# A change to a kernel

A Trainium2 kernel in Tile. Each change is traced through the code before it is run; then its result is given, and at the end why.

## The inputs

From the reference program:

~~~python
D_MODEL = 1024
BATCH = 1
SEQ = 1024
DEPTH = 1
N_MIXERS = 4
RMS_EPS = 1e-6
N_MOD = 6
SB_HEADS = 16
SB_HEAD_DIM = D_MODEL // SB_HEADS
SB_QBLOCK = 128
GLA_HEADS = 4
GLA_DK = D_MODEL // (2 * GLA_HEADS)
GLA_DV = D_MODEL // GLA_HEADS
GLA_GATE_RANK = 16
GLA_GATE_TAU = 16.0
GLA_CHUNK = 64
GLA_IN = 2 * GLA_HEADS * GLA_DK + 2 * GLA_HEADS * GLA_DV + GLA_GATE_RANK
CONV_WIDTH = 3
DIL_PATTERNS = ((128, 1), (512, 4), (2048, 16))
DIL_GROUPS = len(DIL_PATTERNS)
DIL_HEADS = 8
DIL_HEAD_DIM = 64
DIL_QBLOCK = 128
MOE_GROUPS = 4
MOE_PER_GROUP = 8
MOE_EXPERTS = MOE_GROUPS * MOE_PER_GROUP
MOE_TOPK = 2
MOE_D_FF = D_MODEL // 2
MOE_BLOCK = 128
N_SB = (DEPTH + 3) // N_MIXERS
N_GLA = (DEPTH + 2) // N_MIXERS
N_CONV = (DEPTH + 1) // N_MIXERS
N_DIL = DEPTH // N_MIXERS
kernel_name = "hybrid_sb_gla_conv_dilated_hmoe"
_drawn_inputs = setup_inputs
def setup_inputs(seed: int = 0) -> dict:
    key = jax.random.key(seed)
    keys = jax.random.split(key, 26)
    D = D_MODEL
    def nrm(i, shape, scale):
        return jax.random.normal(keys[i], shape, jnp.float32) * scale
    sb_w = SB_HEADS * SB_HEAD_DIM
    gla_dqk = GLA_HEADS * GLA_DK
    gla_dv = GLA_HEADS * GLA_DV
    dil_w = DIL_HEADS * DIL_HEAD_DIM
    return {
        "x": nrm(0, (BATCH, SEQ, D), 1.0),
        "c": nrm(1, (BATCH, D), 1.0),
        "ada_w": nrm(2, (DEPTH, D, N_MOD * D), 0.5 * D ** -0.5),
        "ada_b": nrm(3, (DEPTH, N_MOD * D), 0.01),
        "norm_g": 1.0 + nrm(4, (DEPTH, 2, D), 0.02),
        "final_g": 1.0 + nrm(5, (D,), 0.02),
        "sb_w_in": nrm(6, (N_SB, D, 3 * sb_w), D ** -0.5),
        "sb_w_out": nrm(7, (N_SB, sb_w, D), sb_w ** -0.5),
        "gla_w_in": nrm(8, (N_GLA, D, GLA_IN), D ** -0.5),
        "gla_w_gate_up": nrm(9, (N_GLA, GLA_GATE_RANK, gla_dqk), GLA_GATE_RANK ** -0.5),
        "gla_b_gate": nrm(10, (N_GLA, gla_dqk), 0.01),
        "gla_norm_g": 1.0 + nrm(11, (N_GLA, GLA_DV), 0.02),
        "gla_w_out": nrm(12, (N_GLA, gla_dv, D), gla_dv ** -0.5),
        "conv_w_in": nrm(13, (N_CONV, D, 3 * D), D ** -0.5),
        "conv_w": nrm(14, (N_CONV, CONV_WIDTH, D), CONV_WIDTH ** -0.5),
        "conv_b": nrm(15, (N_CONV, D), 0.01),
        "conv_w_out": nrm(16, (N_CONV, D, D), D ** -0.5),
        "dil_w_in": nrm(17, (N_DIL, D, DIL_GROUPS * 3 * dil_w), D ** -0.5),
        "dil_w_out": nrm(18, (N_DIL, dil_w, D), dil_w ** -0.5),
        "moe_w_grp": nrm(19, (DEPTH, D, MOE_GROUPS), D ** -0.5),
        "moe_b_grp": nrm(20, (DEPTH, MOE_GROUPS), 0.01),
        "moe_w_exp": nrm(21, (DEPTH, D, MOE_EXPERTS), D ** -0.5),
        "moe_b_exp": nrm(22, (DEPTH, MOE_EXPERTS), 0.01),
        "moe_w_gate": nrm(23, (DEPTH, MOE_EXPERTS, D, MOE_D_FF), D ** -0.5),
        "moe_w_up": nrm(24, (DEPTH, MOE_EXPERTS, D, MOE_D_FF), D ** -0.5),
        "moe_w_down": nrm(25, (DEPTH, MOE_EXPERTS, MOE_D_FF, D), MOE_D_FF ** -0.5),
    }
def setup_inputs(seed=0):
    import zlib
    import numpy as np
    out = dict(_drawn_inputs(seed))
    spreads = {}
    factors = {'ada_b': 4.209, 'norm_g': 5.038, 'final_g': 2.696, 'moe_b_grp': 8.0, 'moe_b_exp': 8.0}
    for name, (base, spread) in spreads.items():
        noise = np.random.default_rng([zlib.crc32(name.encode()), seed]).standard_normal(out[name].shape)
        drawn = base * np.exp(spread * noise) if base else spread * noise
        out[name] = __import__('jax').numpy.asarray(drawn.astype(out[name].dtype))
    for name, factor in factors.items():
        out[name] = (out[name] * factor).astype(out[name].dtype)
    return out
~~~

## The kernel

This version passes the check below. Parts that the changes do not touch are left out, as marked.

~~~python
import collections
import functools
import itertools
from contextlib import ExitStack
import concourse.bass as bass
import concourse.tile as tile
from concourse import mybir
from concourse.masks import make_identity
from concourse._compat import with_exitstack
F32 = mybir.dt.float32
F32R = mybir.dt.float32r
BF16 = mybir.dt.bfloat16
I32 = mybir.dt.int32
U32 = mybir.dt.uint32
AF = mybir.ActivationFunctionType
ALU = mybir.AluOpType
PSUM = bass.MemoryType.PSUM
DRAM = bass.MemoryType.DRAM
P = 128
D = 1024
T = 1024
NT = T // P
ND = D // P
H = 16
NP = H // 2
E = 32
FF = 512
NF = FF // P
EPS = 1e-6
NBLK = 46
RO = 6
LFIRST = 14
RM = 4
SLEAD = 2
BGLAG = 4
BG0, BG1, BGP, BGD = 64, 8, 4, 1
HT1 = 10
NADA = 6
AD0, AD1 = 3, 2
WQAT = (-3, 1)
WOAT = 84
OOB = 1 << 20
NEG = -1e30
def dap(ap, offset, pattern):
    return bass.AP(tensor=ap.tensor, offset=ap.offset + offset, ap=pattern)
@with_exitstack
def decoder_layer(ctx, tc, x, c, ada_w, ada_b, norm_g, final_g, w_in, w_out, w_grp, b_grp,
                  w_exp, b_exp, w_gate, w_up, w_down, out, dbg=None):
    nc = tc.nc
    AX = mybir.AxisListType.X
    ctx.enter_context(tc.manual_schedule())
    const = ctx.enter_context(tc.tile_pool(name="const", bufs=1))
    big = ctx.enter_context(tc.tile_pool(name="big", bufs=1))
    dram = ctx.enter_context(tc.tile_pool(name="dram", bufs=1, space=DRAM))
    ps = ctx.enter_context(tc.tile_pool(name="ps", bufs=1, space=PSUM))
    sm = ctx.enter_context(tc.tile_pool(name="sm", bufs=1))
    actx = ExitStack()
    sma = actx.enter_context(tc.tile_pool(name="sma", bufs=1))
    cnt = [0]
    turn = {}
    free_b = collections.deque((big, f"b{i}") for i in range(NBLK))
    free_m = collections.deque((ps, f"m{i}") for i in range(4))
    free_z = collections.deque((ps, f"z{i}") for i in range(2))
    held = {}
    def take(slots, shape, dt, nm):
        cnt[0] += 1
        if not slots:
            raise RuntimeError(f"no slot for {nm}: " + str(collections.Counter(v[3] for v in held.values() if v[1] is slots)))
        pool, tag = slots.popleft()
        t = pool.tile(list(shape), dt, tag=tag, name=f"{nm}{cnt[0]}")
        held[id(t)] = (t, slots, (pool, tag), nm)
        return t
    def free(*tiles):
        for t in tiles:
            _, slots, tag, _ = held.pop(id(t))
            slots.append(tag)
    def blk(shape=(P, 1024), dt=F32, nm="b"):
        return take(free_b, shape, dt, nm)
    def pm(shape=(P, 512), nm="pm"):
        return take(free_m, shape, F32, nm)
    def pz(nm="z"):
        return take(free_z, [P, 2, 512], F32, nm)
    def small(shape, dt=F32, nm="s", bufs=2, pool=sm):
        cnt[0] += 1
        k = turn[nm] = turn.get(nm, -1) + 1
        return pool.tile(list(shape), dt, tag=f"{nm}_{k % bufs}", name=f"{nm}{cnt[0]}", bufs=1)
    def mm3(pt, lh, ll, rh, rl, start, stop):
        nc.tensor.matmul(pt, lh, rh, start=start, stop=False)
        nc.tensor.matmul(pt, lh, rl, start=False, stop=False)
        nc.tensor.matmul(pt, ll, rh, start=False, stop=stop)
    def split(raw, hi_eng="s", lo_eng="v", keep=False):
        shape = list(raw.shape)
        hi, lo = blk(shape, F32R, nm="hi"), blk(shape, F32R, nm="lo")
        if hi_eng == "s":
            nc.scalar.copy(hi, raw)
        else:
            nc.vector.tensor_copy(hi, raw)
        (nc.vector if lo_eng == "v" else nc.gpsimd).tensor_tensor(lo, raw, hi, op=ALU.subtract)
        if not keep:
            free(raw)
        return hi, lo
    ident = const.tile([P, P], F32, name="ident")
    make_identity(nc, ident)
    ones = const.tile([P, 1], F32, name="ones")
    nc.vector.memset(ones, 1.0)
    epsc = const.tile([P, 1], F32, name="epsc")
    nc.vector.memset(epsc, EPS)
    mhalf = const.tile([P, 1], F32, name="mhalf")
    nc.vector.memset(mhalf, -0.5)
    o_d = dram.tile([D, T], F32, name="o_d")
    mod_d = dram.tile([1, 4096], F32, name="mod_d")
    h2_d = dram.tile([T, D], F32, name="h2_d")
    x1_d = dram.tile([T, D], F32, name="x1_d")
    y2_d = dram.tile([2 * T, D], F32, name="y2_d")
    rows = blk((72, P), nm="rows")
    nc.scalar.dma_start(rows[64:72, :], dap(c, 0, [[P, ND], [1, P]]))
    nc.scalar.dma_start(rows[0:48, :], dap(ada_b, 0, [[P, 48], [1, P]]))
    nc.scalar.dma_start(rows[48:64, :], dap(norm_g, 0, [[P, 16], [1, P]]))
    def rms_stats(xt):
        junk = blk(nm="junk")
        ss = small([P, 1], nm="ss")
        nc.scalar.activation(junk, xt, AF.Square, accum_out=ss)
        free(junk)
        ms = small([P, 1], nm="ms")
        nc.vector.tensor_scalar(ms, ss, 1.0 / D, EPS, op0=ALU.mult, op1=ALU.add)
        rstd = small([P, 1], nm="rstd", bufs=8)
        nc.gpsimd.tensor_tensor(rstd, ms, mhalf, op=ALU.pow)
        return rstd
    xh = {}
    def load_xh(half):
        for t in range(half * 4, half * 4 + 4):
            xh[t] = blk(nm="x")
            nc.sync.dma_start(xh[t], x[0, t * P:(t + 1) * P, :])
    def norm_x(half):
        ts = range(half * 4, half * 4 + 4)
        rst = [rms_stats(xh[t]) for t in ts]
        for t, r in zip(ts, rst):
            nc.scalar.activation(xh[t], xh[t], AF.Copy, scale=r)
    def load_v(cc):
        raws = []
        for j in range(2):
            r = blk((P, 4, 256), nm="wv")
            nc.sync.dma_start(r, dap(w_in, 4 * j * P * 3072 + 2048 + cc * 256,
                                     [[3072, P], [P * 3072, 4], [1, 256]]))
            raws.append(r)
        return raws
    def load_qk(hp, which):
        r = blk((P, ND, P), nm="wq")
        nc.sync.dma_start(r, dap(w_in, which * 1024 + hp * P, [[3072, P], [P * 3072, ND], [1, P]]))
        return r
    load_xh(0)
    wv_raw = load_v(0)
    pt = pm()
    nc.tensor.transpose(pt[:, :72], rows, ident[:72, :72])
    cols = const.tile([P, 72], F32, name="cols")
    nc.scalar.copy(cols, pt[:, :72])
    free(pt, rows)
    csig = const.tile([P, ND], F32, name="csig")
    nc.scalar.activation(csig, cols[:, 64:72], AF.Sigmoid)
    nc.vector.tensor_tensor(csig, csig, cols[:, 64:72], op=ALU.mult)
    bias_c = cols[:, 0:48]
    ng_c = cols[:, 48:64]
    norm_x(0)
    wv0 = [split(r, lo_eng="g", keep=True) for r in wv_raw]
    hTh = [blk(dt=F32R, nm="hTh") for _ in range(ND)]
    hTl = [blk(dt=F32R, nm="hTl") for _ in range(ND)]
    htp = {}
    def ht_transpose(half, d, pt=None):
        own = pt is None
        if own:
            pt = pm()
        for j in range(4):
            nc.tensor.transpose(pt[:, j * P:(j + 1) * P], xh[half * 4 + j][:, d * P:(d + 1) * P], ident)
        htp[half, d] = (pt, own)
    TT = {}
    def ht_evac(half, d):
        pt, own = htp.pop((half, d))
        sl = slice(half * 512, half * 512 + 512)
        if d % 2 == 0:
            TT[half, d // 2] = blk((P, 2, 512), nm="tt")
        tt = TT[half, d // 2][:, d % 2, :]
        nc.scalar.activation(hTh[d][:, sl], pt, AF.Copy, scale=s1c[:, d:d + 1])
        if d in (2, 4, 6):
            nc.scalar.activation(tt, pt, AF.Copy, scale=s1c[:, d:d + 1])
        else:
            nc.vector.tensor_scalar(tt, pt, s1c[:, d:d + 1], None, op0=ALU.mult)
        if own:
            free(pt)
        (nc.gpsimd if d in (1, 3, 5) else nc.vector).tensor_tensor(hTl[d][:, sl], tt, hTh[d][:, sl], op=ALU.subtract)
        if d == ND - 1:
            free(*[xh.pop(half * 4 + j) for j in range(4)])
    def ht_shift(half, d):
        sl = slice(half * 512, half * 512 + 512)
        tt = TT[half, d // 2][:, d % 2, :]
        nc.scalar.activation(hTh[d][:, sl], tt, AF.Identity, bias=sh1c[:, d:d + 1])
        nc.vector.scalar_tensor_tensor(hTl[d][:, sl], tt, sh1c[:, d:d + 1], hTh[d][:, sl],
                                       op0=ALU.add, op1=ALU.subtract)
        if d % 2:
            free(TT.pop((half, d // 2)))
    zt = [pz(), pz()]
    for d in range(7):
        ht_transpose(0, d, zt[d // 2][:, d % 2, :] if d < 4 else None)
    mod1 = const.tile([P, 16], F32, name="mod1")
    s1c = const.tile([P, ND], F32, name="s1c")
    sh1c = mod1[:, 0:8]
    ADA = {}
    def ada_load(s, k):
        ADA[s, k] = a = blk(nm="ada")
        nc.sync.dma_start(a, dap(ada_w, k * P * 6144 + s * 1024, [[6144, P], [1, 1024]]))
    def ada_sum(s, k):
        a = ADA.pop((s, k))
        if k == 0:
            ADA[s] = blk(nm="acc")
            nc.vector.tensor_scalar(ADA[s], a, csig[:, 0:1], None, op0=ALU.mult)
        else:
            nc.vector.scalar_tensor_tensor(ADA[s], a, csig[:, k:k + 1], ADA[s], op0=ALU.mult, op1=ALU.add)
        free(a)
    def ada_cols(s):
        acc = ADA.pop(s)
        pt = pm()
        for m in range(8):
            nc.tensor.matmul(pt[:, m:m + 1], acc[:, m * P:(m + 1) * P], ones, start=True, stop=True)
        free(acc)
        cs = slice(8 * s, 8 * s + 8)
        nc.vector.tensor_tensor(mod1[:, cs], pt[:, 0:8], bias_c[:, cs], op=ALU.add)
        free(pt)
    for k in range(ND):
        ada_load(1, k)
        ada_sum(1, k)
    ada_cols(1)
    nc.vector.scalar_tensor_tensor(s1c, mod1[:, 8:16], 1.0, ng_c[:, 0:8], op0=ALU.add, op1=ALU.mult)
    load_xh(1)
    for k in range(NADA):
        ada_load(0, k)
    for d in range(ND):
        ht_evac(0, d)
        if d == 1:
            ht_transpose(0, ND - 1, zt[0][:, 0, :])
    free(*zt)
    norm_x(1)
    def v_shift():
        acc, onesm = blk((P, 256), nm="va"), blk((P, P), nm="on")
        nc.gpsimd.memset(onesm, 1.0)
        for k in range(ND):
            w = wv_raw[k // 4][:, k % 4, :]
            if k == 0:
                nc.vector.tensor_scalar(acc, w, sh1c[:, 0:1], None, op0=ALU.mult)
            else:
                nc.vector.scalar_tensor_tensor(acc, w, sh1c[:, k:k + 1], acc, op0=ALU.mult, op1=ALU.add)
        free(*wv_raw)
        pt = pm()
        nc.tensor.matmul(pt[:, 0:256], onesm, acc, start=True, stop=True)
        free(acc, onesm)
        for v in VP[0]:
            nc.vector.tensor_tensor(v, v, pt[:, None, 0:256].to_broadcast([P, 4, 256]), op=ALU.add)
        free(pt)
    VP = {}
    def v_tile(cc, t):
        if t % 4 == 0:
            VP.setdefault(cc, []).append(blk((P, 4, 256), nm="v"))
        pt = pm()
        ts = slice(t * P, (t + 1) * P)
        for d in range(ND):
            h, l = WV[cc][d // 4]
            mm3(pt[:, 0:256], hTh[d][:, ts], hTl[d][:, ts], h[:, d % 4, :], l[:, d % 4, :],
                d == 0, d == ND - 1)
            if d % 2 and d < ND - 1:
                yield
        nc.vector.tensor_copy(VP[cc][t // 4][:, t % 4, :], pt[:, 0:256])
        free(pt)
        if t == NT - 1:
            for w in WV.pop(cc):
                free(*w)
        yield
    def vproj(cc):
        return itertools.chain(*[v_tile(cc, t) for t in range(NT)])
    QK = {}
    def qk_half(hp, which, half):
        if half == 0:
            QK.setdefault(hp, []).extend(blk(dt=F32R, nm="qk") for _ in range(2))
        hi, lo = QK[hp][2 * which:2 * which + 2]
        wh, wl = WQ[hp, which]
        sl = slice(half * 512, half * 512 + 512)
        pt = pm()
        for d in range(ND):
            mm3(pt, wh[:, d, :], wl[:, d, :], hTh[d][:, sl], hTl[d][:, sl], d == 0, d == ND - 1)
            if d < ND - 1:
                yield
        nc.scalar.copy(hi[:, sl], pt)
        nc.vector.tensor_tensor(lo[:, sl], pt, hi[:, sl], op=ALU.subtract)
        free(pt)
        if half == 1:
            free(*WQ.pop((hp, which)))
        yield
    def proj(hp):
        return itertools.chain(*[qk_half(hp, which, half) for which in range(2) for half in range(2)])
    acc2 = {}
    rowq = []
    wait = [0]
    def ada2():
        todo = [(q, j) for q in range(8) for j in range(4)]
        raws = {}
        def load(n):
            if n < len(todo):
                q, j = todo[n]
                raws[n] = a = blk((P, 2, 512), nm="ad2")
                nc.sync.dma_start(a, dap(ada_w, 2 * j * P * 6144 + 2048 + q * 512,
                                         [[6144, P], [P * 6144, 2], [1, 512]]))
        for n in range(BGD):
            load(n)
        for n, (q, j) in enumerate(todo):
            load(n + BGD)
            if q % 2 == 0 and j == 0:
                acc2[q // 2] = blk((P, 2, 512), nm="acc2")
            ac = acc2[q // 2][:, q % 2, :]
            a = raws.pop(n)
            for k in (2 * j, 2 * j + 1):
                if k == 0:
                    nc.vector.tensor_scalar(ac, a[:, 0, :], csig[:, 0:1], None, op0=ALU.mult)
                else:
                    nc.vector.scalar_tensor_tensor(ac, a[:, k % 2, :], csig[:, k:k + 1], ac,
                                                   op0=ALU.mult, op1=ALU.add)
            free(a)
            if j == 3:
                rowq.append(q)
            yield
    def ada2_row(q):
        pt = pm()
        nc.tensor.matmul(pt[0:1, :], ones, acc2[q // 2][:, q % 2, :], start=True, stop=True)
        mr = blk((1, 512), nm="mr")
        nc.sync.dma_start(mr, dap(ada_b, 2048 + q * 512, [[512, 1], [1, 512]]))
        nc.vector.tensor_tensor(mr, pt[0:1, :], mr, op=ALU.add)
        free(pt)
        nc.gpsimd.dma_start(mod_d[0:1, q * 512:(q + 1) * 512], mr)
        free(mr)
        if q % 2:
            free(acc2.pop(q // 2))
    def bg_step():
        advance(bg, 1)
        if rowq:
            wait[0] += 1
            if wait[0] >= BGLAG:
                wait[0] = 0
                ada2_row(rowq.pop(0))
    def advance(g, n):
        for _ in range(n):
            if next(g, "end") == "end":
                return
    def run_all(g):
        for _ in g:
            pass
    AU = {}
    AT = {}
    carry = {}
    def s_unit(hp, i, cch):
        qh, ql, kh, kl = QK[hp]
        n = min(512, (i + 1) * P - cch * 512)
        diag = cch == i // 4
        z = pz()
        qs = slice(i * P, (i + 1) * P)
        ks = slice(cch * 512, cch * 512 + n)
        for n_, (a, b) in enumerate(((qh, kh), (qh, kl), (ql, kh))):
            for h in range(2):
                hs = slice(64 * h, 64 * h + 64)
                nc.tensor.matmul(z[:, h, :n], a[hs, qs], b[hs, ks], start=n_ == 0, stop=n_ == 2)
        p = blk((P, 2, 512), nm="p")
        s = small([P, 2, 513], nm="S", bufs=3, pool=sma)
        nc.scalar.activation(s[:, :, :n], z[:, :, :n], AF.Sigmoid, scale=-0.125)
        nc.scalar.activation(p[:, :, :n], z[:, :, :n], AF.Sigmoid, scale=0.125)
        if diag:
            for t, f in ((s, 1.0), (p, 0.0)):
                nc.gpsimd.affine_select(t[:, :, n - P:n], t[:, :, n - P:n], pattern=[[0, 2], [-1, P]],
                                        compare_op=ALU.is_gt, fill=f, base=0, channel_multiplier=1)
            nc.gpsimd.memset(s[:, :, n:n + 1], 1.0)
        else:
            CP[hp, i, cch] = carry[hp]
        free(z)
        SU.append((hp, i, cch, p, s, n))
        carry[hp] = s
    SU = []
    CP = {}
    def s_scan():
        if not SU:
            return
        hp, i, cch, p, s, n = SU.pop(0)
        if (hp, i, cch) in CP:
            nc.vector.tensor_copy(s[:, :, n:n + 1], CP.pop((hp, i, cch))[:, :, 0:1])
        for h in range(2):
            r = s[:, h, 0:n][:, ::-1]
            nc.vector.tensor_tensor_scan(r, r, r, s[:, h, n:n + 1], op0=ALU.mult, op1=ALU.bypass)
        nc.vector.tensor_tensor(p[:, :, :n], p[:, :, :n], s[:, :, 1:n + 1], op=ALU.mult)
        AU[hp, i, cch] = p
    def t_micro(hp, i):
# ... lines 394 to 398 left out
        def one(p, h, cch, nj):
            pt = pm((P, 4, P))
            for j in range(nj):
                nc.tensor.transpose(pt[:, j, :], p[:, h, j * P:(j + 1) * P], ident)
            nc.scalar.copy(at[h][cch][:, 0:nj, qo:qo + P], pt[:, 0:nj, :])
            free(pt)
            if h == 1:
                free(p)
        ops = []
        for cch in range(i // 4 + 1):
            p = AU.pop((hp, i, cch))
            for h in range(2):
                ops.append(functools.partial(one, p, h, cch, min(4, i + 1 - cch * 4)))
        return ops
    def av_micro(hp, g):
        vt = VP[hp // 2]
        vo = (hp % 2) * P
        nj = 2 * g + 2
        box = []
        def one(j0):
            at = AT[hp, g]
            if j0 == 0:
                box.append(pm())
            pa = box[0]
            for j in (j0, j0 + 1):
                q0 = P if j == nj - 1 else 0
                for h in range(2):
                    nc.tensor.matmul(pa[64 * h:64 * h + 64, q0:256],
                                     vt[j // 4][:, j % 4, vo + 64 * h:vo + 64 * h + 64],
                                     at[h][j // 4][:, j % 4, q0:256], start=j == 0, stop=j == nj - 1)
# ... lines 429 to 440 left out
    NU = len(units)
    pend = []
    def due(n_):
        ops = []
        for item in [q for q in pend if q[0] <= n_]:
            pend.remove(item)
            ops += item[1](*item[2:])
        return ops
    def weave(ops, fill, nf):
        advance(fill, nf)
        for op in ops:
            op()
# ... lines 453 to 459 left out
    WQ, WV, LQ, LV = {}, {0: wv0}, {}, {}
    def weights(n_):
        for d, at, fn in ((2, wq_at, lambda k: LQ.__setitem__(k, load_qk(*k))),
                          (0, wq_at, lambda k: WQ.__setitem__(k, split(LQ.pop(k)))),
                          (2, wv_at, lambda k: LV.__setitem__(k, load_v(k))),
                          (0, wv_at, lambda k: WV.__setitem__(k, [split(r) for r in LV.pop(k)]))):
            k = at.get(n_ + d)
            if k is not None:
                fn(k)
    wo_raw, wo = {}, []
    def load_wo(d):
        if d < ND:
            wo_raw[d] = r = blk(nm="wor")
            nc.sync.dma_start(r, w_out[0, d * P:(d + 1) * P, :])
    def load_o(t):
        r = blk((P, ND, P), nm="or")
        nc.sync.dma_start(r, o_d[:, t * P:(t + 1) * P].rearrange("(d p) q -> p d q", p=P))
        return r
    def mod_row(i, nm):
        b = blk(nm=nm)
        nc.sync.dma_start(b, mod_d[0:1, i * 1024:(i + 1) * 1024].to_broadcast([P, 1024]))
        return b
    def load_x(t):
        xt = blk(nm="xr")
        nc.sync.dma_start(xt, x[0, t * P:(t + 1) * P, :])
        return xt
    OR, XR, OT, ROW = {}, {}, {}, {}
    wr = const.tile([P, ND, 40], F32, name="wr")
# ... lines 488 to 490 left out
    br = const.tile([P, 40], F32, name="br")
# ... lines 492 to 494 left out
    io128 = const.tile([P, P], F32, name="io128")
    nc.gpsimd.iota(io128, pattern=[[1, P]], base=0, channel_multiplier=0, allow_small_or_imprecise_dtypes=True)
    iogrp = const.tile([P, 32], F32, name="iogrp")
    nc.gpsimd.iota(iogrp, pattern=[[1, 4], [0, 8]], base=0, channel_multiplier=0, allow_small_or_imprecise_dtypes=True)
    tokv = const.tile([P, 2, NT], F32, name="tokv")
    nc.gpsimd.iota(tokv, pattern=[[1024, 2], [P, NT]], base=-OOB, channel_multiplier=1,
                   allow_small_or_imprecise_dtypes=True)
    tri = const.tile([P, P], BF16, name="tri")
# ... lines 503 to 505 left out
    onesb = const.tile([P, P], BF16, name="onesb")
    nc.vector.memset(onesb, 1.0)
    macc0 = const.tile([P, 32], BF16, name="macc0")
    nc.vector.memset(macc0, 0.0)
    mcum = [macc0]
    posall = const.tile([P, 2 * NT], F32, name="posall")
    cb = const.tile([P, 40], F32, name="cb")
    def rows_load():
        g1r, sh2r, s2r = (mod_row(i, nm) for i, nm in enumerate(("g1r", "sh2r", "s2r")))
        ngr = blk(nm="ngr")
        nc.sync.dma_start(ngr, dap(norm_g, 1024, [[0, P], [1, 1024]]))
        nc.vector.scalar_tensor_tensor(s2r, s2r, 1.0, ngr, op0=ALU.add, op1=ALU.mult)
        free(ngr)
        ROW.update(g1=g1r, sh2=sh2r, s2=s2r)
    H2 = {}
    ST = {}
    def l_transpose(t, src, q):
        if q == 0:
            ST[t] = blk((P, ND, P), nm="sT")
        pt = pm((P, 4, P))
        for j in range(4):
            nc.tensor.transpose(pt[:, j, :], src[:, (4 * q + j) * P:(4 * q + j + 1) * P], ident)
        nc.scalar.copy(ST[t][:, 4 * q:4 * q + 4, :], pt)
        free(pt)
    def l_mm(t):
        sT = ST.pop(t)
        pl = pm()
        for d in range(ND):
            nc.tensor.matmul(pl[:, 0:40], sT[:, d, :], wr[:, d, :], start=d == 0, stop=d == ND - 1)
        free(sT)
        return pl
    def o_unit(t):
# ... lines 538 to 543 left out
        ss = small([P, 2], nm="ss2")
        z = [pz(), pz()]
        def post(nh):
            ns = slice(nh * 512, nh * 512 + 512)
            nc.vector.tensor_tensor(x1[:, ns], z[nh][:, 0, :], ROW["g1"][:, ns], op=ALU.mult)
            free(z[nh])
            nc.vector.tensor_tensor(x1[:, ns], x1[:, ns], xt[:, ns], op=ALU.add)
            nc.scalar.activation(xt[:, ns], x1[:, ns], AF.Square, accum_out=ss[:, nh:nh + 1])
            nc.vector.tensor_tensor(u[:, ns], x1[:, ns], ROW["s2"][:, ns], op=ALU.mult)
            H2[t] = (u, None)
        for n in range(2 * ND):
# ... lines 555 to 561 left out
            if n < 2 * ND - 1:
                yield
        nc.gpsimd.dma_start(x1_d[ts, :], x1)
        if dbg == "x1":
            nc.sync.dma_start(out[0, ts, :], x1)
        free(*osp)
        free(xt, x1)
        ms = small([P, 1], nm="ms")
        nc.vector.tensor_tensor(ms, ss[:, 0:1], ss[:, 1:2], op=ALU.add)
        nc.vector.tensor_scalar(ms, ms, 1.0 / D, EPS, op0=ALU.mult, op1=ALU.add)
        rstd = small([P, 1], nm="rstd2", bufs=3)
        nc.gpsimd.tensor_tensor(rstd, ms, mhalf, op=ALU.pow)
        H2[t] = (u, rstd)
        yield
    def h2_unit(t):
        u, rstd = H2[t]
        h2 = blk(nm="h2")
        if t < NT - 1:
            nc.vector.scalar_tensor_tensor(h2, u, rstd, ROW["sh2"], op0=ALU.mult, op1=ALU.add)
        else:
            nc.scalar.activation(h2, u, AF.Copy, scale=rstd)
            nc.gpsimd.tensor_tensor(h2, h2, ROW["sh2"], op=ALU.add)
        nc.gpsimd.dma_start(h2_d[t * P:(t + 1) * P, :], h2)
        if dbg == "h2":
            nc.sync.dma_start(out[0, t * P:(t + 1) * P, :], h2)
        free(h2)
    def r_logits(t):
        u, rstd = H2.pop(t)
        pl = l_mm(t)
        free(u)
        H2[t] = (pl, rstd)
    def top8(src, n, nm):
        m = small([P, 8], nm=nm + "m")
        nc.vector.max(m, src)
        i = small([P, 8], U32, nm=nm + "i")
        nc.vector.max_index(i, m, src)
        f = small([P, n], nm=nm + "f")
        nc.vector.tensor_copy(f, i[:, 0:n])
        return m, f
    def r_pick(t):
        pl, rstd = H2.pop(t)
        L = small([P, 40], nm="L")
        nc.vector.scalar_tensor_tensor(L, pl[:, 0:40], rstd, cb, op0=ALU.mult, op1=ALU.add)
        free(pl)
        gm, gf = top8(L[:, 0:8], 1, "g")
        inl = small([P, 32], nm="inl")
        nc.vector.tensor_scalar(inl, iogrp, gf, NEG, op0=ALU.not_equal, op1=ALU.mult)
        nc.vector.tensor_tensor(inl, inl, L[:, 8:40], op=ALU.add)
        em, ef = top8(inl, 2, "e")
        Mf = [small([P, 32], nm="M1", bufs=3), small([P, 32], nm="M2", bufs=3)]
        for k in range(2):
            nc.vector.tensor_scalar(Mf[k], io128[:, 0:32], ef[:, k:k + 1], None, op0=ALU.is_equal)
        Mb = small([P, 32], BF16, nm="Mb", bufs=3)
        nc.vector.tensor_tensor(Mb, Mf[0], Mf[1], op=ALU.add)
        df = small([P, 4], nm="df")
        nc.vector.tensor_scalar(df, L[:, 0:4], gm[:, 0:1], None, op0=ALU.subtract)
        e1, e2 = small([P, 4], nm="e1"), small([P, 4], nm="e2")
        nc.scalar.activation(e1, df, AF.Sigmoid)
        nc.scalar.activation(e2, df, AF.Sigmoid, scale=-1.0)
        dm = small([P, 1], nm="dm")
        nc.vector.tensor_tensor(dm, em[:, 0:1], em[:, 1:2], op=ALU.subtract)
        gt = small([P, 2], nm="gt")
        nc.scalar.activation(gt[:, 0:1], dm, AF.Sigmoid)
        nc.scalar.activation(gt[:, 1:2], dm, AF.Sigmoid, scale=-1.0)
        for k in range(2):
            nc.vector.tensor_scalar(vals[:, 2 * t + k, 0, :], Mf[k], tokv[:, k, t:t + 1], None, op0=ALU.mult)
        mprev = mcum[-1]
        mnext = small([P, 32], BF16, nm="macc", bufs=4)
        nc.vector.tensor_tensor(mnext, mprev, Mb, op=ALU.add)
        mcum.append(mnext)
        nc.vector.reciprocal(e2, e2)
        den = small([P, 1], nm="den")
# ... lines 634 to 639 left out
    def r_pos(t):
        Mb, mprev, Mf = H2.pop(t)
        pp = pm()
        nc.tensor.matmul(pp[:, 0:32], tri, Mb, start=True, stop=False)
        nc.tensor.matmul(pp[:, 0:32], onesb, mprev, start=False, stop=True)
        H2[t] = (pp, Mf)
    def r_slot(t):
        pp, Mf = H2.pop(t)
        oh = []
        for k in range(2):
# ... lines 650 to 653 left out
            ohs = small([P, P], nm="ohs", bufs=3)
            nc.vector.tensor_scalar(ohs, io128, posall[:, tk:tk + 1], None, op0=ALU.is_equal)
            oh.append(ohs)
        free(pp)
        H2[t] = oh
    def r_table(t):
        for k, ohs in enumerate(H2.pop(t)):
            tk = 2 * t + k
            nc.tensor.matmul(tblp[:, 0:64], ohs, vals[:, tk].rearrange("p a e -> p (a e)"),
                             start=tk == 0, stop=tk == 2 * NT - 1)
    MU = []
    for e in range(E + 1):
# ... lines 666 to 669 left out
    RAW = {}
    SPL = {}
    def m_load(n):
        if n >= len(MU):
            return
        kind, e, q = MU[n]
        rs = []
        for j in range(2):
            if kind == "gu":
                r = blk((P, 2, 512), nm="wr")
                nc.sync.dma_start(r, (w_gate, w_up)[j][0, e, q * 256:(q + 1) * 256, :].rearrange(
                    "(p k) f -> p k f", p=P))
            else:
                r = blk(nm="wr")
                nc.sync.dma_start(r, w_down[0, e, (q + j) * P:(q + j + 1) * P, :])
            rs.append(r)
        RAW[n] = rs
    nload = [0]
    def m_fill(reserve, upto=LFIRST):
        while len(free_b) - 2 >= reserve and nload[0] < min(upto, len(MU)):
            m_load(nload[0])
            nload[0] += 1
    def m_split(n):
        if n >= len(MU):
            return
        rs = RAW.pop(n)
        SPL[n] = [split(r, lo_eng="g" if (n % 6 == 1 and j == 1) else "v") for j, r in enumerate(rs)]
    def o_stream():
        for t in range(NT):
            for k, _ in enumerate(o_unit(t)):
                if k == 5 and t + 1 < NT:
                    OT[t + 1] = split(OR.pop(t + 1), lo_eng="g")
                elif k == 6 and t + 1 < NT:
                    XR[t + 1] = load_x(t + 1)
                elif k == 12 and t + 2 < NT:
                    OR[t + 2] = load_o(t + 2)
                if t == 0:
                    if k in (2, 4):
                        l_transpose("sh2", ROW["sh2"], k // 2 - 1)
                    elif k == 6:
                        pl = l_mm("sh2")
                        nc.vector.tensor_tensor(cb, pl[:, 0:40], br, op=ALU.add)
                        free(pl)
                else:
                    if k == 2:
                        h2_unit(t - 1)
                    elif k == 4:
                        l_transpose(t - 1, H2[t - 1][0], 1)
                    elif k == 7:
                        r_logits(t - 1)
                    elif k == 8:
                        r_pick(t - 1)
                    if t == NT - 1 and k == 14:
                        r_pos(t - 1)
                        r_slot(t - 1)
                if t >= 2:
                    if k == 1:
                        r_pos(t - 2)
                        r_slot(t - 2)
                    elif k == 5:
                        r_table(t - 2)
                if k == 13:
                    l_transpose(t, H2[t][0], 0)
                if k == 15:
                    m_fill(RO)
                yield
    first = itertools.chain(*[v_tile(0, t) for t in range(NT)],
                            *[qk_half(0, w, half) for half in range(2) for w in range(2)])
    bg = ada2()
    wq0 = []
    for n_, _ in enumerate(first):
        if HT1 <= n_ < HT1 + ND:
            ht_transpose(1, n_ - HT1)
            ht_evac(1, n_ - HT1)
        k, r = divmod(n_ - AD0, AD1)
        if r == 0 and 0 <= k < ND:
            ada_sum(0, k)
            if k + NADA < ND:
                ada_load(0, k + NADA)
            elif k + NADA < ND + 2:
                wq0.append(load_qk(0, k + NADA - ND))
            if k == ND - 1:
                ada_cols(0)
                for d in range(ND):
                    ht_shift(0, d)
                for w in range(2):
                    WQ[0, w] = split(wq0[w])
        if n_ == 4 * NT + 1:
            v_shift()
        if 4 * NT + 2 <= n_ < 4 * NT + 2 + ND:
            ht_shift(1, n_ - 4 * NT - 2)
        if n_ >= BG0 and n_ % BG1 == 0:
            bg_step()
        if n_ >= 32 and n_ % 4 == 3:
            weights((n_ - 67) // 4)
    vgen = None
    n_ = 0
    for hp in range(NP):
        fill = []
        steps = 0
        if hp + 1 < NP:
            fill.append(proj(hp + 1))
            steps += 32
        if hp % 2 == 0 and hp + 2 < NP:
            vgen = vproj(hp // 2 + 1)
        if vgen is not None:
            fill.append(itertools.islice(vgen, 16) if hp % 2 == 0 else vgen)
            steps += 17
        fill = itertools.chain(*fill)
        for u, (i, cch) in enumerate(units):
            weights(n_)
            d = n_ - WOAT
            if -2 <= d < ND - 2:
                load_wo(d + 2)
            if 0 <= d < ND:
                wo.append(split(wo_raw.pop(d), lo_eng="gv"[d % 2]))
            if hp == NP - 1:
                if u == 6:
                    OR[0] = load_o(0)
                if u == 10:
                    OT[0] = split(OR.pop(0))
                    rows_load()
                if u == 11:
                    OR[1] = load_o(1)
                    XR[0] = load_x(0)
            s_unit(hp, i, cch)
            if u == NU - 1:
                free(*QK.pop(hp))
            weave(due(n_), fill, steps * (u + 1) // NU - steps * u // NU)
            s_scan()
            if hp < BGP:
                bg_step()
            if cch == 0:
                pend.append((n_ + 3, t_micro, hp, i))
                if i % 2 == 1:
                    pend.append((n_ + 4, av_micro, hp, i // 2))
            n_ += 1
        run_all(fill)
        if hp == NP - 2:
            free(*hTh, *hTl)
    vals = blk((P, 2 * NT, 2, 32), nm="vals")
    tblp = pm(nm="tblp")
    ost = o_stream()
    for k in range(n_, n_ + 6):
        weave(due(k), ost if dbg != "o" else iter(()), 4)
    actx.close()
    more = ctx.enter_context(tc.tile_pool(name="more", bufs=1))
    free_b.extend((more, f"c{i}") for i in range(3))
    if dbg == "o":
        for t in range(8):
            tmp = blk()
            nc.sync.dma_start(tmp, o_d[t * P:(t + 1) * P, :])
            nc.sync.dma_start(out[0, t * P:(t + 1) * P, :], tmp)
        return
    run_all(ost)
    t = NT - 1
    m_fill(0)
    l_transpose(t, H2[t][0], 1)
# ... lines 828 to 835 left out
    if dbg in ("x1", "h2"):
        return
    def tables(src, n, nm):
        wrap = small([P, n], nm=nm + "w", bufs=1, pool=more)
        nc.vector.tensor_scalar(wrap, src[:, 0, :], 1024.0 - OOB, -1024.0, op0=ALU.is_ge, op1=ALU.mult)
        gi = small([P, n], I32, nm=nm + "gi", bufs=1, pool=more)
        nc.vector.scalar_tensor_tensor(gi, src[:, 0, :], float(OOB), wrap, op0=ALU.add, op1=ALU.add)
        si = small([P, n], I32, nm=nm + "si", bufs=1, pool=more)
        nc.vector.tensor_scalar(si, src[:, 0, :], float(OOB), None, op0=ALU.add)
        gate = small([P, n], nm=nm + "g", bufs=1, pool=more)
        nc.vector.tensor_copy(gate, src[:, 1, :])
        return gate, si, gi
    xgs = [blk(nm="xg") for i in range(3)]
    for g in xgs:
        nc.gpsimd.memset(g, 0.0)
    ysr = [blk(nm="ys") for i in range(2)]
    gate, sidx, gidx = tables(tblp[:, 0:64].rearrange("p (a e) -> p a e", a=2), 32, "tb")
    free(tblp)
    def gather(xg, idx):
        nc.gpsimd.indirect_dma_start(out=xg[:, :], out_offset=None, in_=h2_d[:, :],
                                     in_offset=bass.IndirectOffsetOnAxis(ap=idx, axis=0),
                                     bounds_check=T - 1, oob_is_err=False)
    scat = []
    def scatter(ys, idx):
        s = nc.gpsimd.indirect_dma_start(out=y2_d[:, :], out_offset=bass.IndirectOffsetOnAxis(ap=idx, axis=0),
                                         in_=ys[:, :], in_offset=None, bounds_check=2 * T - 1, oob_is_err=False)
        for o in scat:
            tc.declare_no_dep(s.ins, o.ins, reason="each token row of a choice belongs to one expert")
        scat.append(s)
    XT = {}
    GU = {}
    HH = {}
    def x_chunk(xg, c):
        k0 = c // 2 * 256 + c % 2
        return xg[:, k0:k0 + 255:2]
    def xt_unit(e):
        xg = xgs[e % 3]
        h, l = blk((P, ND, P), F32R, nm="xTh"), blk((P, ND, P), F32R, nm="xTl")
        for q in range(2):
            pt = pm((P, 4, P))
            for j in range(4):
                nc.tensor.transpose(pt[:, j, :], x_chunk(xg, 4 * q + j), ident)
            sl = slice(4 * q, 4 * q + 4)
            nc.scalar.copy(h[:, sl, :], pt)
            nc.vector.tensor_tensor(l[:, sl, :], pt, h[:, sl, :], op=ALU.subtract)
            free(pt)
        XT[e] = (h, l)
    def gu_mm(n, e, q):
# ... lines 884 to 888 left out
        for k2 in range(2):
            k = 2 * q + k2
            for s in range(2):
                nc.tensor.matmul(gu[:, s, :], xh_[:, k, :], sp[s][0][:, k2, :], start=k == 0, stop=False)
            for s in range(2):
                nc.tensor.matmul(gu[:, s, :], xh_[:, k, :], sp[s][1][:, k2, :], start=False, stop=False)
            for s in range(2):
                nc.tensor.matmul(gu[:, s, :], xl_[:, k, :], sp[s][0][:, k2, :], start=False, stop=k == ND - 1)
        for s in sp:
            free(*s)
    def act_unit(e):
        gu = GU.pop(e)
        free(*XT.pop(e))
        sg = blk((P, 512), nm="sg")
        nc.scalar.activation(sg, gu[:, 0, :], AF.Sigmoid)
        nc.vector.tensor_tensor(sg, sg, gu[:, 0, :], op=ALU.mult)
        nc.vector.tensor_tensor(sg, sg, gu[:, 1, :], op=ALU.mult)
        free(gu)
        HH[e] = sg
    def ht_unit(e):
        hh = HH.pop(e)
        pt = pm((P, 4, P))
        for j in range(4):
            nc.tensor.transpose(pt[:, j, :], hh[:, j * P:(j + 1) * P], ident)
        free(hh)
        hhl = blk((P, 2, 4, P), F32R, nm="hhl")
        hth, htl = hhl[:, 0], hhl[:, 1]
        nc.scalar.copy(hth, pt)
        nc.vector.tensor_tensor(htl, pt, hth, op=ALU.subtract)
        free(pt)
        HH[e] = hhl
    def dn_mm(n, e, f0):
        if f0 == 0:
            GU["y", e] = [pm(), pm()]
        py = GU["y", e]
        hth, htl = HH[e][:, 0], HH[e][:, 1]
        sp = SPL.pop(n)
        for j in range(2):
            f = f0 + j
            for a, b in ((hth, 0), (hth, 1), (htl, 0)):
                for nh in range(2):
                    ns = slice(nh * 512, nh * 512 + 512)
                    nc.tensor.matmul(py[nh], a[:, f, :], sp[j][b][:, ns],
                                     start=f == 0 and a is hth and b == 0, stop=f == NF - 1 and a is htl)
        for s in sp:
            free(*s)
    g2r = mod_row(3, "g2r")
    def y_unit(e):
        py = GU.pop(("y", e))
        free(HH.pop(e))
        ys = ysr[e % 2]
        for nh in range(2):
            nc.scalar.activation(ys[:, nh * 512:nh * 512 + 512], py[nh], AF.Copy, scale=gate[:, e:e + 1])
        free(*py)
        (nc.vector if e == E - 1 else nc.gpsimd).tensor_tensor(ys, ys, g2r, op=ALU.mult)
        scatter(ys, sidx[:, e:e + 1])
# ... lines 945 to 968 left out
        nc.vector.tensor_scalar(xb, xb, 1.0, float(P), op0=ALU.add, op1=ALU.mult)
# ... lines 970 to 1073 left out
    FX = {}
    def f_load(t):
        ya, yb = blk(nm="ya"), blk(nm="yb")
        nc.sync.dma_start(ya, y2_d[t * P:(t + 1) * P, :])
        nc.sync.dma_start(yb, y2_d[T + t * P:T + (t + 1) * P, :])
        FX[t] = (ya, yb)
# ... lines 1080 to 1084 left out
        ss = small([P, 1], nm="ss", bufs=3, pool=more)
        nc.scalar.activation(yb, x1, AF.Square, accum_out=ss)
        ms = small([P, 1], nm="fms", bufs=3, pool=more)
        nc.scalar.activation(ms, ss, AF.Identity, scale=1.0 / D, bias=epsc)
        rstd = small([P, 1], nm="frstd", bufs=3, pool=more)
        nc.gpsimd.tensor_tensor(rstd, ms, mhalf, op=ALU.pow)
        free(ya, yb)
        FX[t] = rstd
    def f_out(t):
        x1 = x1s[t]
        nc.vector.scalar_tensor_tensor(x1, x1, FX.pop(t), fgr, op0=ALU.mult, op1=ALU.mult)
        nc.scalar.dma_start(out[0, t * P:(t + 1) * P, :], x1)
# ... lines 1097 to 1105 left out
_INS = ["x", "c", "ada_w", "ada_b", "norm_g", "final_g", "sb_w_in", "sb_w_out", "moe_w_grp", "moe_b_grp",
        "moe_w_exp", "moe_b_exp", "moe_w_gate", "moe_w_up", "moe_w_down"]
def kernel(**inputs):
# ... lines 1109 to 1115 left out
    for name in _INS:
        a = _np.ascontiguousarray(inputs[name])
        arrays[f"in_{name}_dram"] = a
        args.append(nc.dram_tensor(f"in_{name}_dram", a.shape, _mybir.dt.from_np(a.dtype), kind="ExternalInput").ap())
    args.append(nc.dram_tensor("out_0_dram", (1, T, D), F32, kind="ExternalOutput").ap())
# ... lines 1121 to 1125 left out
~~~

## The check

Each version is built for the chip and then run in the instruction-level simulator with its race detector on. The run must end, and the outputs must be finite and agree with the reference within bounds. A version can fail by a data race, a semaphore race, a deadlock, NaN or inf, wrong values, a read of memory that it has not written, or a refusal by the build. The simulator fills memory that was never written with NaN and refuses most reads of bytes that still belong to an earlier tile. Tile gives a tile its slot at its first write; tiles of one tag take their slots in the order in which the code first writes them, while other ready work may be reordered; a deadlock over slots is found when the kernel is built. The race detector takes semaphore waits and drains, with what follows from them, as order. Queue order serves between TensorE's matmuls and transposes, except in the row-tile case below; on another engine it does not order a compute instruction's write after an earlier compute instruction's read, whatever the distance. It also counts as data races, when nothing orders them, two engines on one PSUM bank and 32-partition quadrant, reads included; two matmuls from different row tiles of one tiling mode into one bank and quadrant; and two Pool instructions in which different Q7 cores both read or both write the same 16 partitions, the cores being counted from each operand's start partition. A wait on an engine's compute instruction covers its earlier compute instructions. Most reads of SBUF or PSUM bytes last written under another tensor's name are refused, padding included.

## Change 1, to the kernel above

~~~diff
--- before.py
+++ after.py
@@ -34,9 +34,17 @@
 SLEAD = 2
 BGLAG = 4
 BG0, BG1, BGP, BGD = 64, 8, 4, 1
-HT1 = 10
-NADA = 6
-AD0, AD1 = 3, 2
+AD0 = 3
+AD1 = 2
+WQ0 = (8, 11)
+ADC = 22
+QKB = 25
+HT1 = 23
+HT2 = 25
+HT3 = 40
+VB = 36
+EVA = ((1, 3, 5, 7), (2, 4, 6))
+EVG = ((0, 2, 4, 6), (1, 3, 5))
 WQAT = (-3, 1)
 WOAT = 84
 OOB = 1 << 20
@@ -173,32 +181,44 @@
             nc.tensor.transpose(pt[:, j * P:(j + 1) * P], xh[half * 4 + j][:, d * P:(d + 1) * P], ident)
         htp[half, d] = (pt, own)
     TT = {}
+    TT = {}
     def ht_evac(half, d):
         pt, own = htp.pop((half, d))
         sl = slice(half * 512, half * 512 + 512)
         if d % 2 == 0:
             TT[half, d // 2] = blk((P, 2, 512), nm="tt")
         tt = TT[half, d // 2][:, d % 2, :]
-        nc.scalar.activation(hTh[d][:, sl], pt, AF.Copy, scale=s1c[:, d:d + 1])
-        if d in (2, 4, 6):
-            nc.scalar.activation(tt, pt, AF.Copy, scale=s1c[:, d:d + 1])
+        sc = s1c[:, d:d + 1]
+        sh = sh1c[:, d:d + 1]
+        if half == 0:
+            nc.scalar.activation(hTh[d][:, sl], pt, AF.Copy, scale=sc)
         else:
-            nc.vector.tensor_scalar(tt, pt, s1c[:, d:d + 1], None, op0=ALU.mult)
+            nc.scalar.activation(hTh[d][:, sl], pt, AF.Identity, scale=sc, bias=sh)
+        if d in EVA[half]:
+            if half == 0:
+                nc.scalar.activation(tt, pt, AF.Copy, scale=sc)
+            else:
+                nc.scalar.activation(tt, pt, AF.Identity, scale=sc, bias=sh)
+        else:
+            nc.vector.tensor_scalar(tt, pt, sc, None if half == 0 else sh, op0=ALU.mult,
+                                    **({} if half == 0 else dict(op1=ALU.add)))
         if own:
             free(pt)
-        (nc.gpsimd if d in (1, 3, 5) else nc.vector).tensor_tensor(hTl[d][:, sl], tt, hTh[d][:, sl], op=ALU.subtract)
+        (nc.gpsimd if d in EVG[half] else nc.vector).tensor_tensor(hTl[d][:, sl], tt, hTh[d][:, sl], op=ALU.subtract)
+        if half == 1 and d % 2:
+            free(TT.pop((1, d // 2)))
         if d == ND - 1:
             free(*[xh.pop(half * 4 + j) for j in range(4)])
-    def ht_shift(half, d):
-        sl = slice(half * 512, half * 512 + 512)
-        tt = TT[half, d // 2][:, d % 2, :]
+    def ht_shift(d):
+        sl = slice(0, 512)
+        tt = TT[0, d // 2][:, d % 2, :]
         nc.scalar.activation(hTh[d][:, sl], tt, AF.Identity, bias=sh1c[:, d:d + 1])
         nc.vector.scalar_tensor_tensor(hTl[d][:, sl], tt, sh1c[:, d:d + 1], hTh[d][:, sl],
                                        op0=ALU.add, op1=ALU.subtract)
         if d % 2:
-            free(TT.pop((half, d // 2)))
+            free(TT.pop((0, d // 2)))
     zt = [pz(), pz()]
-    for d in range(7):
+    for d in range(ND - 1):
         ht_transpose(0, d, zt[d // 2][:, d % 2, :] if d < 4 else None)
     mod1 = const.tile([P, 16], F32, name="mod1")
     s1c = const.tile([P, ND], F32, name="s1c")
@@ -230,30 +250,57 @@
     ada_cols(1)
     nc.vector.scalar_tensor_tensor(s1c, mod1[:, 8:16], 1.0, ng_c[:, 0:8], op0=ALU.add, op1=ALU.mult)
     load_xh(1)
-    for k in range(NADA):
+    wq_raw = [load_qk(0, 0), load_qk(0, 1)]
+    for k in range(ND):
         ada_load(0, k)
+    ht_transpose(0, ND - 1)
     for d in range(ND):
         ht_evac(0, d)
-        if d == 1:
-            ht_transpose(0, ND - 1, zt[0][:, 0, :])
-    free(*zt)
     norm_x(1)
-    def v_shift():
-        acc, onesm = blk((P, 256), nm="va"), blk((P, P), nm="on")
-        nc.gpsimd.memset(onesm, 1.0)
+    def w_shift(ws, n):
+        acc = blk((P, n), nm="wa")
         for k in range(ND):
-            w = wv_raw[k // 4][:, k % 4, :]
+            w = ws[k // (ND // len(ws))][:, k % (ND // len(ws)), :]
             if k == 0:
                 nc.vector.tensor_scalar(acc, w, sh1c[:, 0:1], None, op0=ALU.mult)
             else:
                 nc.vector.scalar_tensor_tensor(acc, w, sh1c[:, k:k + 1], acc, op0=ALU.mult, op1=ALU.add)
-        free(*wv_raw)
+        free(*ws)
+        return acc
+    def v_shift():
+        acc, onesm = w_shift(wv_raw, 256), blk((P, P), nm="on")
+        nc.gpsimd.memset(onesm, 1.0)
         pt = pm()
         nc.tensor.matmul(pt[:, 0:256], onesm, acc, start=True, stop=True)
         free(acc, onesm)
-        for v in VP[0]:
-            nc.vector.tensor_tensor(v, v, pt[:, None, 0:256].to_broadcast([P, 4, 256]), op=ALU.add)
+        nc.vector.tensor_tensor(VP[0][0], VP[0][0], pt[:, None, 0:256].to_broadcast([P, 4, 256]), op=ALU.add)
         free(pt)
+    qkb = const.tile([P, 2], F32, name="qkb")
+    qkp = []
+    def qk_shift():
+        pt = pm()
+        for w in range(2):
+            acc = w_shift([wq_raw[w]], P)
+            nc.tensor.matmul(pt[:, w:w + 1], acc, ones, start=True, stop=True)
+            free(acc)
+        nc.vector.tensor_copy(qkb, pt[:, 0:2])
+        free(pt)
+    def qk_first():
+        for w in range(2):
+            wh, wl = WQ[0, w]
+            pt = pm()
+            for d in range(ND):
+                mm3(pt, wh[:, d, :], wl[:, d, :], hTh[d][:, 0:512], hTl[d][:, 0:512], d == 0, d == ND - 1)
+                yield
+            qkp.append(pt)
+    def qk_first_out():
+        QK[0] = [blk(dt=F32R, nm="qk") for _ in range(4)]
+        for w, pt in enumerate(qkp):
+            hi, lo = QK[0][2 * w:2 * w + 2]
+            nc.scalar.activation(hi[:, 0:512], pt, AF.Identity, bias=qkb[:, w:w + 1])
+            nc.vector.scalar_tensor_tensor(lo[:, 0:512], pt, qkb[:, w:w + 1], hi[:, 0:512],
+                                           op0=ALU.add, op1=ALU.subtract)
+            free(pt)
     VP = {}
     def v_tile(cc, t):
         if t % 4 == 0:
@@ -733,31 +780,33 @@
                 if k == 15:
                     m_fill(RO)
                 yield
-    first = itertools.chain(*[v_tile(0, t) for t in range(NT)],
-                            *[qk_half(0, w, half) for half in range(2) for w in range(2)])
+    first = itertools.chain(*[v_tile(0, t) for t in range(4)], qk_first(), *[v_tile(0, t) for t in range(4, NT)],
+                            qk_half(0, 0, 1), qk_half(0, 1, 1))
     bg = ada2()
-    wq0 = []
     for n_, _ in enumerate(first):
-        if HT1 <= n_ < HT1 + ND:
-            ht_transpose(1, n_ - HT1)
-            ht_evac(1, n_ - HT1)
         k, r = divmod(n_ - AD0, AD1)
         if r == 0 and 0 <= k < ND:
             ada_sum(0, k)
-            if k + NADA < ND:
-                ada_load(0, k + NADA)
-            elif k + NADA < ND + 2:
-                wq0.append(load_qk(0, k + NADA - ND))
-            if k == ND - 1:
-                ada_cols(0)
-                for d in range(ND):
-                    ht_shift(0, d)
-                for w in range(2):
-                    WQ[0, w] = split(wq0[w])
-        if n_ == 4 * NT + 1:
+        if n_ in WQ0:
+            w = WQ0.index(n_)
+            WQ[0, w] = split(wq_raw[w], keep=True)
+        if n_ == ADC:
+            ada_cols(0)
+        if n_ == QKB:
+            qk_shift()
+        d = n_ - HT1
+        if 0 <= d < ND:
+            ht_transpose(1, d, zt[d % 4 // 2][:, d % 2, :])
+        d = n_ - HT2
+        if 0 <= d < ND:
+            ht_evac(1, d)
+        if n_ == 31:
+            qk_first_out()
+        if n_ == VB:
             v_shift()
-        if 4 * NT + 2 <= n_ < 4 * NT + 2 + ND:
-            ht_shift(1, n_ - 4 * NT - 2)
+            free(*zt)
+        if HT3 <= n_ < HT3 + ND:
+            ht_shift(n_ - HT3)
         if n_ >= BG0 and n_ % BG1 == 0:
             bg_step()
         if n_ >= 32 and n_ % 4 == 3:
~~~

### Trace

1. The hunks, in order.
   - Constants: NADA is removed. AD0, AD1, WQ0, ADC, QKB, HT1 to HT3, VB, EVA and EVG are set.
   - `ht_evac`: half 1 now applies the shift `sh1c` itself and frees its `tt`. Half 0 stays unshifted. `ht_shift(d)` serves half 0 only.
   - Prologue: two `wq` raws and eight `ada` blocks are loaded, `ht_transpose(0, 7)` takes an m slot, and `zt` stays held.
   - `w_shift`, `v_shift` (now `VP[0][0]` only), `qk_shift` (new const `qkb`), `qk_first` (two m slots) and `qk_first_out` (four `qk` blocks).
   - `first` has a new order, and the loop body calls the new pieces at fixed `n_`.

2. Numbering of `first`. `v_tile` yields at d = 1, 3, 5 and once at its end, so 4 times. Tiles 0 to 3 give n_ = 0..15. `qk_first` yields after every d, 8 per w: w=0 gives 16..23 and w=1 gives 24..31. Tiles 4 to 7 give 32..47, and the two `qk_half` calls give 48..55 and 56..63. The total of 64 leaves BG0 = 64 unreached here.

3. Do the b slots (46) suffice? Before the ada loads, x half 0 holds 4, `wv_raw` 2, `wv0` 4, hTh and hTl 16, x half 1 4 and `wq_raw` 2, which is 32. Eight ada blocks make 40. In `ht_evac(0, ·)` four `tt` make 44, then the four x blocks go, leaving 40. `junk` touches 41. Tile 0's `v` block makes 41 and the ada accumulator 42 for a moment. At n_=8 the count is 39+2 = 41, and at n_=11 again 41. After n_=22 it is 37. `qk_shift` leaves 35. At n_=31 one half-1 `tt` and four `qk` make 40, and n_=32 adds a `v` block for 41 before x half 1 goes. All fit.

4. Do the m slots (4) suffice here? Transposes d = 4, 5, 6 hold three. `ada_cols(1)` borrows the fourth, and `ht_transpose(0, 7)` then takes it. All four are freed by the evacuations. During `qk_first`, at n_=22 one is held plus one for `ada_cols(0)`. At n_=25 two are held plus one for `qk_shift`. It fits.

5. The ada chain: sums run at n_ = 3, 5, ..., 17, eight of them, and `ada_cols(0)` at 22 writes `mod1[:, 0:8]`. The first reader of `sh1c` is `qk_shift` and `ht_evac(1, 0)`, both at n_=25. Writers come first under the same tile name, so this closes.

6. `zt` reuse: `ht_transpose(1, d, zt[d % 4 // 2][:, d % 2, :])` runs at 23+d and `ht_evac(1, d)` at 25+d. For d=4 the transpose comes at 27 into the bank of d=0, evacuated at 25. For d=7 it comes at 30, with d=3 evacuated at 28. Each bank is 512 fp32, one 2 KiB bank, so transposes and readers touch one bank only through tracked accesses of one tile. `free(*zt)` at 36 follows the last evacuation at 32.

7. Does `v_tile(0, 4)` read half 1 before it is written? Its segment before n_=32 uses d = 0, 1, written at 25 and 26. The segments for n_ = 33, 34, 35 use d up to 7, and d=7 was evacuated in the body of n_=32. The order holds. For tiles 5 to 7 all is already there.

8. Is each shift counted once? Tiles 0 to 3 use unshifted half 0 and receive the bias of `v_shift` at 36, in `VP[0][0]` alone. Tiles 4 to 7 use shifted half 1. `ht_shift` for half 0 runs at 40..47, after `qk_first` has read it. `qk_half(0, w, 1)` reads half 1 only. The arithmetic is consistent. In `qk_shift`, `acc` as stationary operand against `ones` sums over partitions and yields one value per q or k column, which is what a per-partition bias needs. The second column's `start=True` clears written-bits of the bank and not data, as the Trainium skill's PSUM page states, so column 0 stays.

9. Legality: the `tensor_scalar` with scalars `sc` and `sh` and the Identity activations read PSUM on VectorE and ScalarE. The Pool subtract reads `tt` and `hTh`, both SBUF. `qk_first_out` gives its vector instruction one PSUM tensor and one SBUF tensor. Nothing here is refused.

10. Are both PSUM results in `qkp` when `qk_first_out` runs? The generator is:
    `mm3(...)`, then `yield`, inside the d loop, and `qkp.append(pt)` after that loop.
    For w=0 the last yield is n_=23, and the append happens when the generator resumes to produce n_=24. For w=1, d=7 yields n_=31. The body `if n_ == 31: qk_first_out()` runs while the generator is suspended at that yield. Its append comes only when n_=32 is requested. At the call, `qkp` is therefore `[pt of w=0]`.

11. Consequence: `for w, pt in enumerate(qkp)` makes one trip. `QK[0]` gets four blocks, and `hi, lo = QK[0][0:2]` are written in columns 0..511. The k pair, `QK[0][2:4]`, gets nothing. The k result is appended later, is never read, and its m slot is never freed.

12. Could something else write k's columns 0..511? `qk_half(0, 1, 1)` has half = 1, so `sl` is 512..1023, and it skips the `extend`. `proj(hp + 1)` writes only pairs from 1 up. `qk_first_out` is called nowhere else. Nothing closes the gap.

13. Who reads it? `s_unit(0, i, cch)` unpacks `qh, ql, kh, kl = QK[hp]` and multiplies with `b[hs, ks]`, where `ks = slice(cch * 512, ...)`. For cch = 0, for instance i = 0 with n = 128, this is `kh[hs, 0:128]`. Pair 0 must compute chunk 0 for each query block, as `if cch == 0` schedules the transposes. Those bytes lie in a slot whose older tile's data, or never-written memory, is still there.

14. Could the leaked m slot stop the build first with "no slot"? In the pairs, the fill, `pa` or one transient tile, and the leak make three of four. At the start of the o phase, `tblp`, `pa` or a transient, and the leak also make three. In the experts, two `py`, one transient and the leak make four. Parts of `o_unit`, `gu_mm`, `r_slot` and `overflow_lists` are left out, so a fifth demand there is not shown. By the printed lines it fits.

15. Weighing: the unwritten k half for pair 0 is certain on every schedule and is met at the first score matmul. Slot exhaustion is only a possibility through unseen lines. The forecast is a refused read in `s_unit(0, ·, 0)` of the k blocks' columns 0..511.

Verdict before the run: it reads memory that it has not written, or goes out of bounds (chance of passing: 3 in 100).

### Result

The version read memory that it had not written, or went out of bounds.

~~~text
RuntimeError: Attempt to read data for sbuf tensor qk117_620 (id: 125) accessed memory that's potentially conflicting with
  - acc97_384 (line 78, id: 112)
~~~

## Trying a fix

Steps 10 to 13 found it: `qk117` is the third of four `qk` blocks, `QK[0][2]`, read as `kh`; its slot last held `acc97`, the ada accumulator. The repair must list both PSUM tiles by `n_ == 31`, so `qkp.append(pt)` moves to allocation, which also ends the leaked m slot.

~~~diff
--- before.py
+++ after.py
@@ -290,8 +290,8 @@
             wh, wl = WQ[0, w]
             pt = pm()
+            qkp.append(pt)
             for d in range(ND):
                 mm3(pt, wh[:, d, :], wl[:, d, :], hTh[d][:, 0:512], hTl[d][:, 0:512], d == 0, d == ND - 1)
                 yield
-            qkp.append(pt)
     def qk_first_out():
         QK[0] = [blk(dt=F32R, nm="qk") for _ in range(4)]
~~~

At `n_ == 31` the last `mm3` of w=1 has been issued and both tiles are in `qkp`, so all four `qk` blocks get columns 0 to 511 and both m slots are freed before tile 4. No block is added. The count of b slots stays at most near 41 of 46 here. A second fault hidden behind the first, in the later shifts or in left-out lines, is the remaining risk, and it is small. Chance of passing: 90 in 100.

The patched version passed the check.

The run confirms that both halves of pair 0's q and k are now written and that the build finds every slot; the patched version was not run on a chip. The patch cures the fault and gives up nothing of the change. By the code, calling `qk_first_out()` at `n_ == 32` would mend it too (not run).

## Why change 1 failed

The deciding rule, that bytes of an earlier tile may not be read, comes from the check. Before the change `qk_half` copied its own `pt` out inside the same generator, with no `yield` after the last d (`if d < ND - 1: yield`), so no step number outside could come between the last matmul and the copy.

A chip would be harmed too: by the code, the scores of pair 0 would use leftover bytes as its keys 0 to 511 (not run).

The trace in hindsight. Step 10 decided it, with steps 11 to 13 following the late append to the read in `s_unit`. Recounting gives the same yields (16..31 for `qk_first`, 64 in all) and the same b-slot peak, 44 of 46 in the evacuations of half 0. Step 13 left open whether the slot held old data or unwritten bytes; the message settles it as an older tile's data. Step 14's possible slot exhaustion rested partly on left-out lines. The failing run reports no such refusal, and the patched version has no leak, since `qk_first_out` frees the second tile as well.

To carry over. When a change moves work into a generator and a fixed step number triggers its consumer, find the `yield` at which the generator is suspended at that step: the statements after it have not run, so the consumer must not need what they record.
